# A change to a kernel

A Trainium2 kernel in raw Bass. Each change is traced through the code before it is run; then its result is given, and at the end why.

## The inputs

From the reference program:

~~~python
D_MODEL = 1024
BATCH = 1
SEQ = 256
DEPTH = 2
CHUNK = 64
Q_BLOCK = 128
EPS = 1e-6
HEAD_DIM = 64
FOX_HEADS = 8
FOX_W = FOX_HEADS * HEAD_DIM
SB_HEADS = 8
SB_W = SB_HEADS * HEAD_DIM
MLA_HEADS = 8
MLA_Q_RANK = 384
MLA_KV_RANK = 256
MLA_NOPE = 64
MLA_ROPE = 32
MLA_V = 64
MLA_W = MLA_HEADS * MLA_V
ROPE_BASE = 10000.0
N_BRANCH = 3
D_FF = -(-8 * D_MODEL // (3 * 256)) * 256
SPLIT_WIDTHS = (3 * FOX_W, FOX_HEADS, MLA_Q_RANK, MLA_KV_RANK, MLA_ROPE, 3 * SB_W, N_BRANCH * D_MODEL)
IN_WIDTH = int(sum(SPLIT_WIDTHS))
SPLIT_POINTS = [int(p) for p in np.cumsum(SPLIT_WIDTHS)[:-1]]
GRID_W = 64
CTX_LEN = 256
NEG_INF = -1e30
NA_HEADS = 8
NA_HEAD_DIM = 64
NA_WIDTH = NA_HEADS * NA_HEAD_DIM
NA_KH = 8
NA_KW = 16
SGU_GROUPS = 8
SGU_WIDTH = D_MODEL - NA_WIDTH
SGU_GROUP_DIM = SGU_WIDTH // SGU_GROUPS
SGU_CHUNK = 128
HYB_IN = 3 * NA_WIDTH + 2 * SGU_WIDTH
RET_HEADS = 8
RET_QK_DIM = D_MODEL // RET_HEADS
RET_V_DIM = 2 * RET_QK_DIM
RET_CHUNK = 128
D_FF_2 = 2816
def setup_inputs(seed=0):
    out = dict(first_inputs(seed))
    for name, value in second_inputs(seed + 1).items():
        if name != "x":
            out[name + "_2"] = value
    return out
def setup_inputs(seed=0):
    import zlib
    import numpy as np
    out = dict(_drawn_inputs(seed))
    spreads = {}
    factors = {'b_ada': 3.357,
     'g_mla_q': 8.0,
     'g_mla_kv': 4.997,
     'na_rpb_2': 27.712,
     'ffn_conv_b_2': 5.203,
     'sgu_b_2': 2.843}
    for name, (base, spread) in spreads.items():
        noise = np.random.default_rng([zlib.crc32(name.encode()), seed]).standard_normal(out[name].shape)
        drawn = base * np.exp(spread * noise) if base else spread * noise
        out[name] = __import__('jax').numpy.asarray(drawn.astype(out[name].dtype))
    for name, factor in factors.items():
        out[name] = (out[name] * factor).astype(out[name].dtype)
    return out
~~~

## The kernel

This version passes the check below. Parts that the changes do not touch are left out, as marked.

~~~python
from contextlib import ExitStack
import numpy as np
import concourse.bass as bass
from concourse import mybir
F32 = mybir.dt.float32
F32R = mybir.dt.float32r
BF16 = mybir.dt.bfloat16
I32 = mybir.dt.int32
ACT = mybir.ActivationFunctionType
ALU = mybir.AluOpType
AX = mybir.AxisListType
P = 128
T = 256
D = 1024
KD = D // P
DEPTH = 2
H = 8
DH = 64
W = H * DH
WT = W // P
N_BRANCH = 3
MLA_Q, MLA_KV, ROPE = 384, 256, 32
KQ, KKV = MLA_Q // P, MLA_KV // P
DFF = 2816
FT = DFF // P
EPS = 1e-6
NEG = -1e30
N_ADA = 6 * KD
N_COND = 3
ADA_EARLY = 2 * KD
ADA_SLOTS = 2
LOG_EXP_SET = 6
TILE = P
TILES_PER_PANEL = 8
PANEL = TILES_PER_PANEL * TILE
# ... lines 36 to 41 stand in the diff
PANELS_1 = -(-TILES_1 // TILES_PER_PANEL)
assert PANELS_1 % RING == 0
PAR1 = {}
for _name, _n in (("b_ada", N_ADA), ("g_mix", KD), ("g_ffn", KD), ("g_q", KQ), ("g_kv", KKV), ("b_fox", 1)):
    PAR1[_name] = (sum(n for _, n in PAR1.values()), _n)
N_PAR1 = sum(n for _, n in PAR1.values())
T2 = 2 * T
CONV = 3
GRID, WIN = 64, 16
# ... lines 51 to 58 left out
MISC = {}
for _name, _n in (("g_final", KD), ("gn_g", RVT), ("log_decay", 2 * H)):
    MISC[_name] = (sum(n for _, n in MISC.values()), _n)
N_MISC = sum(n for _, n in MISC.values())
# ... lines 63 to 68 left out
def shape_constants():
# ... lines 70 to 82 left out
    first = np.clip(p % GRID - WIN // 2, 0, GRID - WIN)
# ... lines 84 to 104 left out
def columns(arrays):
    at, out = 0, {}
# ... lines 107 to 122 left out
def tape_block1(i, l):
    w = i["w_in"][l]
    fox, mq, mkv = 3 * W, MLA_Q, MLA_KV
    at = np.cumsum([0, fox, H, mq, mkv, ROPE, 3 * W, 3 * D])
# ... lines 127 to 152 left out
def tape_block2(i, j):
# ... lines 154 to 161 left out
    w, w_out = stationary(i["ffn_w_in_2"][j]), i["ffn_w_out_2"][j]
    for c, (first, last) in enumerate(parts_of(j)):
# ... lines 164 to 182 left out
class Signal:
# ... lines 184 to 190 stand in the diff
    return b if rest == 0 and 0 <= b < N_BRANCH else None
# ... lines 192 to 210 left out
def order_block2():
    def ffn(j):
        o = [f"norm{2 + 2 * j}"]
        for c in range(len(parts_of(j))):
            o += [f"conv{j}_{f}_{n}" for f in made_before(j, c) for n in range(2)]
            o += [f"out{1 + 2 * j}_{c}_{f}" for f in range(KD)]
# ... lines 217 to 230 stand in the diff
    for i in range(H + 3):
# ... lines 232 to 240 left out
def two_blocks(nc, tape, ada_first_in, adas, consts, par1, cond_in, pos_in, x_in, par2_in, misc_in, ctx_in, bias_in,
# ... lines 242 to 245 left out
    ORDER = order_block1()
    GROUP = {name: g for g, name in enumerate(ORDER)}
    ORDER2 = order_block2()
    GROUP2 = {name: g for g, name in enumerate(ORDER2)}
    with ExitStack() as ctx:
        def sb(name, *shape, dt=F32):
            return ctx.enter_context(nc.sbuf_tensor(name, [P, *shape], dt))
        def semaphore(name):
            return ctx.enter_context(nc.semaphore(name))
        def signal(name, per_layer):
            return Signal(semaphore(name), per_layer)
        with nc.sbuf_tensor("ring", [P, RING, PANEL], F32) as ring:
# ... lines 258 to 261 left out
        cst = sb("cst", n_const)
        par1_all = sb("par1_all", DEPTH, N_PAR1)
        par = sb("par", N_PAR1)
        ada_sums = sb("ada_sums", N_ADA, 2)
# ... lines 266 to 270 left out
        par2 = sb("par2", DEPTH, N_PAR2)
        misc = sb("misc", N_MISC)
        gains = sb("gains", 4, 2, KD)
        ada_junk = sb("ada_junk", D, dt=BF16)
        ps = ctx.enter_context(nc.psum_tensor("ps", [P, BANKS, 512], F32))
        WORK = 26232
        with nc.sbuf_tensor("work", [P, WORK + (ADA_SLOTS + N_COND) * D], F32) as work:
# ... lines 278 to 287 left out
        def place(*shape):
            a = -(-taken[0] // ALIGN) * ALIGN
            taken[0] = a + int(np.prod(shape))
            assert taken[0] <= work.shape[1], taken[0]
            return a
        def at(a, *shape):
            return shaped(work[:, a:a + int(np.prod(shape))], shape)
        def at_r(a, *shape):
# ... lines 296 to 298 left out
            with ExitStack() as held:
                if a:
                    held.enter_context(nc.sbuf_tensor(f"before_part{parts[0]}", [P, a], F32))
                t = held.enter_context(nc.sbuf_tensor(f"part{parts[0]}", [P, n], F32R))
            return shaped(t[:, 0:n], shape)
        def carve(*shape):
            return at(place(*shape), *shape)
# ... lines 306 to 315 left out
        def par2_of(j, name, a=0, n=None):
            first, width = PAR2[name]
            return par2[:, j, first + a:first + a + (width if n is None else n)]
        def misc_of(name):
            first, width = MISC[name]
            return misc[:, first:first + width]
        ada_at = WORK
        cond = at(ada_at, N_COND, D)
        ada_slots = at(ada_at + N_COND * D, ADA_SLOTS, D)
        xt = x[:, :, 0:T]
        sq = x[:, :, T:T2]
# ... lines 327 to 350 left out
        rstds = [carve(T), keys[:, 0, 0:T], keys[:, 1, 0:T]]
# ... lines 352 to 357 left out
        ada_first = at(0, ADA_EARLY, D)
# ... lines 359 to 361 left out
        rstd2 = carve(T2)
        ln_sum, ln_var, ln_rstd = carve(4), carve(4), carve(4)
        na_max, na_sum, na_recip = carve(2 * H, 2), carve(2 * H, 2), carve(2 * H, 2)
        U2 = place(2, KD, T2)
# ... lines 366 to 380 stand in the diff
        hidden2 = [carve_pair(HIDDEN_2, T2), pair(BASE2, FT, T)]
        wide_conv = carve(3, 2, T2)
        assert taken[0] <= WIDE_Y
# ... lines 384 to 409 left out
        thin_y = at(DECAY, KD, T)
        late_sq = at(DECAY + 8 * T, KD, T)
        landed = [semaphore(f"panel_landed{s}") for s in range(RING)]
        rounded = semaphore("panel_rounded")
# ... lines 414 to 420 stand in the diff
        prep = signal("prep", 14)
        ada_early = signal("ada_early", ADA_EARLY)
        ADA_LATE = N_ADA - ADA_EARLY
        ada_made = signal("ada_made", ADA_LATE + 2 * ADA_EARLY)
        group_done = signal("group_done", len(ORDER))
        mod_made = signal("mod_made", 5)
        squared = signal("squared", 2 * KD)
        log_mean = signal("log_mean", 4)
        rstd_made = signal("rstd_made", 4)
        scaled = signal("scaled", 2 * KD)
# ... lines 431 to 465 left out
        x_mixed = signal("x_mixed", KD)
        ffn_soft = signal("ffn_soft", 3 * FT)
        ffn_prod = signal("ffn_prod", FT)
# ... lines 469 to 475 stand in the diff
            FREED[f"fox_qk{f}"], FREED[f"sb_qk{f}"] = (qk_made, f), (qk_made, 2 * WT + f)
        for n, branch in enumerate(("fox", "sb", "mla")):
            for b in range(2):
                FREED[f"{branch}_v{b}"] = (v_made, 2 * n + b)
# ... lines 480 to 485 left out
        for s in range(STEPS):
            FREED[f"gate{s}"], FREED[f"pv{s}"] = (gate_soft, 3 * s), (y_made, s)
            FREED[f"score{s}"] = (masked, s) if s < 2 * H else (keep_made, s - 2 * H)
            FREED[f"keys{s}"] = (keys_made, s) if s < 2 * H else (stick_log, s - 2 * H)
# ... lines 490 to 498 stand in the diff
            return group_done(GROUP[name], l)
        NORMS, POSTS = 5, 4
# ... lines 501 to 506 left out
        scaled2 = signal("scaled2", NORMS * KD)
# ... lines 508 to 513 left out
        y2_scaled = signal("y2_scaled", POSTS * KD)
# ... lines 515 to 530 left out
        gelu_made = signal("gelu_made", 4)
# ... lines 532 to 609 left out
        def halves_of(m):
            return ((slice(0, T), 0), (slice(T, T2), 1)) if m < 4 else ((slice(0, T), 0),)
        wide_sq, wide_y = at(WIDE_SQ, KD, T2), at(WIDE_Y, KD, T2)
        SQ_OF = [at(WIDE_SQ, KD, T), at(SGU, KD, T2), wide_sq, wide_sq, late_sq]
        Y_OF = [wide_y, wide_y, thin_y, thin_y]
# ... lines 615 to 626 left out
        READ, READ2 = {}, {}
        block = ctx.enter_context(nc.Block())
        @block.sync
        def _(sp):
# ... lines 631 to 641 left out
        def _(pool):
# ... lines 643 to 648 left out
        def _(pe):
            tile_at = [0]
            base = [0]
            def take(n):
                panel, first = divmod(tile_at[0], TILES_PER_PANEL)
# ... lines 654 to 658 left out
                cols = slice(first * TILE, (first + n) * TILE)
# ... lines 660 to 671 left out
            def stream(dsts, blocks):
                n = len(blocks[0])
                last = []
# ... lines 675 to 688 left out
            with pe.Fori(0, DEPTH) as l:
                base[0] = l * PANELS_1
                uk = pairs(u_r, u_l, KD)
                def open_bank(name):
                    g = GROUP[name]
# ... lines 694 to 699 stand in the diff
                    for k, (sig, n, part) in enumerate(parts):
# ... lines 701 to 708 left out
                def values(branch, src_r, src_l, n_k):
                    names = [f"{branch}_v{b}" for b in range(2)]
                    blocks = [pairs(src_r, src_l, n_k, slice(b * P, (b + 1) * P)) for b in range(2)]
                    for mm in stream([open_bank(n) for n in names], blocks):
                        mm.then_inc(group_done.sem, 1)
                    READ[names[-1]] = tile_at[0] // TILES_PER_PANEL
                pe.wait_ge(loaded["cst"], 16)
# ... lines 716 to 782 left out
                def weighted_values(s):
# ... lines 784 to 792 left out
                    cols = slice(h * DH, (h + 1) * DH)
# ... lines 794 to 819 left out
            def open2(name):
                g = GROUP2[name]
                if g >= BANKS:
                    freed, n = FREED2[ORDER2[g - BANKS]]
# ... lines 824 to 891 left out
            def na_by_keys(n):
                for q in range(2):
                    pe.wait_ge(*na_probs_made(2 * n + q))
                    if q == 0 or n < H:
                        dst = open2(f"na_keys{na_part(n, q)}")
                    for k in range(4 if n < H else 2):
                        c = k * P if n < H else k * T + q * P
                        mm = pe.transpose(dst[:, c:c + P], na_probs[:, n % 3, q, k * P:(k + 1) * P], const("ident"))
                    if q == 1 or n < H:
                        mm.then_inc(group2_done.sem, 1)
            def na_values(n):
                h, r = n % H, slice(64 * (n % 2), 64 * (n % 2) + 64)
                dst = open2(f"na_pv{n}")[r, 0:T]
                pe.wait_ge(*na_keys_made(na_part(n, 1 if n < H else 0)))
                if n == 0:
                    pe.wait_ge(*na_v_made(3))
                ks = range(4) if n < H else range(2)
                for k in ks:
# ... lines 910 to 922 stand in the diff
                project2(f"out0_0_{f}", pairs(branches_r, branches_l, KD))
            stat2("post0", y2_squared, 0, YSQ_OF[0], T2)
            feed_forward2(0)
            assert tile_at[0] == TILES_2[0]
# ... lines 927 to 978 left out
        def _(act):
# ... lines 980 to 988 left out
            def sigmoid(dst, src, sig, n, *l):
                act.activation(dst, src, ACT.Exp, scale=-1.0).then_inc(sig.sem, 1)
                act.wait_ge(*sig(3 * n, *l))
                act.activation(dst, dst, ACT.Ln, bias=1.0).then_inc(sig.sem, 1)
# ... lines 993 to 1000 stand in the diff
            act.dma_start(par2[:, :, :], par2_in).then_inc(loaded["par2"], 16)
            act.dma_start(misc[:, :], misc_in).then_inc(loaded["misc"], 16)
            act.wait_ge(loaded["cond"], 16)
            sigmoid(cond_e, cond, prep_act, 0)
            act.wait_ge(*prep(9))
# ... lines 1006 to 1010 left out
            with act.Fori(0, DEPTH) as l:
                layer = l
                base[0] = l * PANELS_1
                def finished(name):
# ... lines 1015 to 1023 stand in the diff
                        act.activation(u_r[:, k, :], sq[:, k, :], ACT.Identity, bias=mod[:, shift * KD + k, 0:1])\
# ... lines 1025 to 1037 left out
                def load_ada(t):
                    if t >= ADA_SLOTS:
# ... lines 1040 to 1047 stand in the diff
                act.activation(fox_l[0:H, :], bank("fox_f")[0:H, 0:T], ACT.Abs, bias=par_of("b_fox")[0:H, :])\
                    .then_inc(fox_soft.sem, 1)
# ... lines 1050 to 1056 left out
                for f in range(KQ + KKV):
                    act.wait_ge(*done(f"lat{f}", l))
                    act.activation(latent[:, f, :], bank(f"lat{f}")[:, 0:T], ACT.Copy).then_inc(lat_made.sem, 1)
                    act.activation(sq[:, f, :], bank(f"lat{f}")[:, 0:T], ACT.Square).then_inc(lat_sq.sem, 1)
# ... lines 1061 to 1168 left out
                act.activation(dst, dst, ACT.Exp, scale=-0.5).then_inc(rstd2_made.sem, 1)
            def load_ada2(t):
# ... lines 1171 to 1176 stand in the diff
                    act.wait_ge(*ready(k))
                    act.activation(SQ_OF[m][:, k, 0:n], x[:, k, 0:n], ACT.Square).then_inc(squared2.sem, 1)
                inverse_rms2(f"norm{m}", rstd2[:, 0:n])
                if chunk is None:
                    return
                for k in range(KD):
                    act.wait_ge(*scaled2(m * KD + k))
                    for cols, c in halves_of(m):
                        a = act.activation(u2_r[:, k, cols], SQ_OF[m][:, k, cols], ACT.Identity,
                                           bias=mod[:, chunk * KD + k, c:c + 1])
                    a.then_inc(u2_round.sem, 1)
            def outputs(m, c, n_parts):
                for f in range(KD):
# ... lines 1190 to 1192 left out
                    src = bank2(name)[:, 0:n]
                    if c == 0:
                        act.activation(Y_OF[m][:, f, :], src, ACT.Copy).then_inc(y2_copied.sem, 1)
                    if c == n_parts - 1:
                        if c > 0:
                            act.wait_ge(*y2_added((c - 1) * KD + f))
                            src = Y_OF[m][:, f, :]
# ... lines 1200 to 1203 left out
            def feed_forward2(j, beside):
# ... lines 1205 to 1207 left out
                def mids(f):
                    for half in range(2):
                        at = half * FT + f
# ... lines 1211 to 1224 left out
                def round_hidden(f):
                    g = j * FT + f
                    act.wait_ge(*conv_whole(g))
                    if f >= slots:
                        part = [c for c, (a, b) in enumerate(parts_of(j)) if a <= f - slots < b][0]
                        act.wait_ge(*done2(f"out{1 + 2 * j}_{part}_{KD - 1}"))
                    act.activation(h_r[:, f % slots, :], raw[:, f % 2, :], ACT.Copy).then_inc(hidden2_round.sem, 1)
                for c, (first, last) in enumerate(parts_of(j)):
# ... lines 1233 to 1237 left out
                            round_hidden(f - 1)
# ... lines 1239 to 1252 stand in the diff
                act.wait_ge(*done2(f"na_qk{f}"))
# ... lines 1254 to 1259 stand in the diff
                    act.wait_ge(*gelu_made(c - 2))
                act.activation(t, part, ACT.Square).then_inc(gelu_sq.sem, 1)
# ... lines 1262 to 1267 left out
            for half, name in enumerate(("sgu_g", "sgu_u")):
                for f in range(4):
                    act.wait_ge(*done2(f"{name}{f}"))
                    act.activation(sgu_in[:, WT + f if half == 0 else f, :], bank2(f"{name}{f}"), ACT.Copy)\
# ... lines 1272 to 1277 stand in the diff
                    for b in range(4):
                        act.wait_ge(*ln_steps(2 + b))
                        act.activation(sgu_t[:, b // 2, (b % 2) * W:(b % 2 + 1) * W], sgu_in[:, WT + b, :], ACT.Square,
                                       accum_out=ln_var[:, b:b + 1]).then_inc(ln_sq.sem, 1)
                    act.wait_ge(*ln_sq(3))
# ... lines 1283 to 1289 stand in the diff
            for t in range(WT):
                act.wait_ge(*mix_whole(t))
                act.activation(branches_r[:, WT + t, :], mix_t[:, t % 2, :], ACT.Copy).then_inc(mix2_round.sem, 1)
            def na_softmax(n):
                p = na_probs[:, n % 3]
                for q in range(2):
                    if q == 0 or n < H:
# ... lines 1297 to 1300 left out
                        src = bank2(f"na_score{part}")
                        if n < H:
                            act.activation(p[:, q, T:T2], src[:, T:T2], ACT.Copy).then_inc(na_copied.sem, 1)
# ... lines 1304 to 1306 left out
                for q in range(2):
                    act.wait_ge(*na_max_made(na_part(n, q if n < H else 0)))
                    cols = slice(0, T2 if n < H else T)
# ... lines 1310 to 1321 stand in the diff
                        act.wait_ge(*done2(name))
                        if n < H:
                            act.activation(na_keys[:, n % 2, :, q * P:(q + 1) * P],
                                           bank2(name).rearrange("p (k q) -> p k q", k=4), ACT.Copy).then_inc(na_keys_made.sem, 1)
# ... lines 1326 to 1333 stand in the diff
                                   bank2(f"na_pv{n}")[r, 0:T], ACT.Copy).then_inc(na_y_round.sem, 1)
            for t in range(ADA_LATE, ADA_LATE + 4):
                load_ada2(t)
# ... lines 1337 to 1343 left out
            act.dma_start(ret_mask, mask_in).then_inc(loaded["mask"], 16)
            norm_in(3, lambda k: x2_made(KD + k), 0)
            act.wait_ge(*u2_made(3 * KD - 1))
            act.dma_start(ret_dist, dist_in).then_inc(loaded["dist"], 16)
# ... lines 1348 to 1352 left out
            for c in range(4):
                for b in range(4):
                    act.wait_ge(*done2(f"ret_v{c}_{b}"))
# ... lines 1356 to 1415 left out
        def _(dve):
# ... lines 1417 to 1428 left out
            pos, ang, kk = rope_0[:, 0, :], rope_0[:, 1, :], rope_c[:, :]
            dve.wait_ge(loaded["pos"], 16)
            dve.wait_ge(loaded["cst"], 16)
            dve.tensor_copy(rope_s[:, :], pos.bitcast(I32)).then_inc(prep.sem, 1)
            dve.wait_ge(*prep(0))
            dve.tensor_scalar(ang, rope_s[:, :], const("inv_freq"), None, ALU.mult).then_inc(prep.sem, 1)
            dve.wait_ge(*prep(1))
            dve.tensor_scalar(kk, ang, 1.0 / turn, whole, ALU.mult, ALU.add).then_inc(prep.sem, 1)
            dve.wait_ge(*prep(2))
            dve.tensor_scalar(kk, kk, whole, None, ALU.subtract).then_inc(prep.sem, 1)
            for n, part in enumerate((part1, part2, part3)):
                dve.wait_ge(*prep(3 + n))
                dve.scalar_tensor_tensor(ang, kk, -part, ang, ALU.mult, ALU.add).then_inc(prep.sem, 1)
            dve.wait_ge(*prep(6))
# ... lines 1443 to 1462 stand in the diff
                before = const("before").unsqueeze(1).to_broadcast([P, 2, P])
                def diagonals(t):
                    return t.rearrange("p (a b) -> p a b", b=P)[:, 0:3:2, :]
                def ada(t):
# ... lines 1467 to 1474 left out
                def modulation(first, last, n):
                    dve.tensor_tensor(mod[:, first:last, 0], ada_sums[:, first:last, 0], par_of("b_ada")[:, first:last], ALU.add)\
                        .then_inc(mod_made.sem, 1)
                    dve.wait_ge(*mod_made(n, l))
                def gain(dst, g, chunk, n):
                    dve.scalar_tensor_tensor(dst[:, :], mod[:, chunk * KD:(chunk + 1) * KD, 0], 1.0, par_of(g),
# ... lines 1481 to 1490 stand in the diff
                def values(n, branch, dst):
                    for b in range(2):
                        dve.wait_ge(*done(f"{branch}_v{b}", l))
                        dve.tensor_copy(dst[:, b, :], bank(f"{branch}_v{b}")).then_inc(v_made.sem, 1)
                def rotate(n, straight, swapped, dst):
# ... lines 1496 to 1502 left out
                    dve.tensor_tensor(dst, rope_t[:, 0, :], rope_t[:, 1, :], ALU.add).then_inc(rope_made.sem, 1)
                dve.tensor_copy(par[:, :], par1_all[:, bass.ds(l, 1), :].rearrange("p a n -> p (a n)"))\
                    .then_inc(mod_made.sem, 1)
                dve.wait_ge(*mod_made(0, l))
# ... lines 1507 to 1535 left out
                def logits(s):
                    b, h = divmod(s, H)
                    src = bank(f"score{s}")[:, 0:3 * P]
# ... lines 1539 to 1618 left out
                for f in range(KD):
                    dve.wait_ge(*done(f"w_out{f}", l))
                    dve.scalar_tensor_tensor(xt[:, f, :], bank(f"w_out{f}")[:, 0:T], mod[:, 2 * KD + f, 0:1], xt[:, f, :],
                                             ALU.mult, ALU.add).then_inc(x_mixed.sem, 1)
                dve.wait_ge(*rstd_made(3, l))
                dve.wait_ge(*x_mixed(KD - 1, l))
# ... lines 1625 to 1628 left out
                for f in range(FT):
# ... lines 1630 to 1639 left out
                    if f < ADA_EARLY:
                        ada(ADA_LATE + f)
                hidden_rest(FT - 1)
# ... lines 1643 to 1649 stand in the diff
                for c in range(n_cond):
                    n = ada2_last(t) - (n_cond - 1 - c)
# ... lines 1652 to 1657 stand in the diff
                    .then_inc(mod2_made.sem, 1)
                dve.wait_ge(*mod2_made(10 * j + n))
            def gain2(j, n, last):
                chunk = (1, 2, 4, 5)[n]
                for c in range(2):
                    m, g = mod[:, chunk * KD:(chunk + 1) * KD, c], par2_of(j, "norm_g", n * KD, KD)
                    if n % 2 == 0:
                        a = dve.scalar_tensor_tensor(gains[:, n, c, :], m, 1.0, g, ALU.add, ALU.mult)
                    else:
                        a = dve.tensor_tensor(gains[:, n, c, :], m, g, ALU.mult)
                    a.then_inc(mod2_made.sem, 1)
# ... lines 1669 to 1686 stand in the diff
                                                     u2_r[:, k, cols].bitcast(F32), ALU.add, ALU.subtract)
                    a.then_inc(u2_made.sem, 1)
# ... lines 1689 to 1700 stand in the diff
                n, conv, raw = (T2, wide_conv, wide_h) if j == 0 else (T, thin_conv, thin_h)
# ... lines 1702 to 1704 left out
                def taps(f):
                    for half in range(2):
                        g = 2 * (j * FT + f) + half
                        at = half * FT + f
                        src = bank2(f"conv{j}_{f}_{half}")[:, 0:n].rearrange("p (s t) -> p s t", s=spans)
                        dst = conv[:, half, f % 2, :].rearrange("p (s t) -> p s t", s=spans)
                        dve.wait_ge(*conv_mid(g))
                        dve.scalar_tensor_tensor(dst[:, :, 1:T], src[:, :, 0:T - 1], par2_of(j, "conv_w", at, 1),
                                                 dst[:, :, 1:T], ALU.mult, ALU.add).then_inc(conv_left.sem, 1)
                        dve.wait_ge(*conv_left(g))
                        dve.scalar_tensor_tensor(dst[:, :, 0:T - 1], src[:, :, 1:T], par2_of(j, "conv_w", 4 * FT + at, 1),
                                                 dst[:, :, 0:T - 1], ALU.mult, ALU.add).then_inc(conv_made.sem, 1)
# ... lines 1717 to 1733 left out
                for c, (first, last) in enumerate(parts_of(j)):
# ... lines 1735 to 1744 left out
                    if c > 0:
                        for f in range(KD):
                            name, y = f"out{1 + 2 * j}_{c}_{f}", Y_OF[1 + 2 * j][:, f, :]
                            dve.wait_ge(*done2(name))
                            dve.wait_ge(*(y2_copied(KD + f) if c == 1 else y2_added((c - 2) * KD + f)))
# ... lines 1750 to 1756 stand in the diff
            norm_in(1, 0, 0)
            dve.wait_ge(loaded["na"], 16 * 3)
# ... lines 1759 to 1762 left out
            def gelu(c):
                part, t = gelu_part(c), sgu_t[:, c % 2, :]
                dve.wait_ge(*gelu_sq(c))
                dve.tensor_scalar(t, t, 0.044715, 1.0, ALU.mult, ALU.add).then_inc(gelu_poly.sem, 1)
                dve.wait_ge(*gelu_poly(c))
# ... lines 1768 to 1774 stand in the diff
            dve.tensor_reduce(ln_sum, gating, AX.X, ALU.add).then_inc(ln_steps.sem, 1)
            dve.wait_ge(*ln_steps(0))
            dve.tensor_scalar(ln_sum, ln_sum, 1.0 / W, None, ALU.mult).then_inc(ln_steps.sem, 1)
# ... lines 1778 to 1781 left out
            dve.wait_ge(*ln_root(1))
# ... lines 1783 to 1790 stand in the diff
                s = mix_t[:, t % 2, :]
                if t >= 2:
                    dve.wait_ge(*mix2_made(t - 2))
                dve.tensor_tensor(s.rearrange("p (b q) -> p b q", b=4), bank2(f"mix{t}").rearrange("p (b q) -> p b q", b=4),
                                  sgu_b[:, t, :].unsqueeze(1).to_broadcast([P, 4, P]), ALU.add).then_inc(mix_biased.sem, 1)
# ... lines 1796 to 1819 left out
            def na_normalise(n):
                p = na_probs[:, n % 3]
                cols = slice(0, T2 if n < H else T)
                dve.wait_ge(*na_exp(2 * n + 1))
                dve.reciprocal(na_recip[:, n, :], na_sum[:, n, :]).then_inc(na_recips.sem, 1)
                dve.wait_ge(*na_recips(n))
# ... lines 1826 to 1839 stand in the diff
                    rest(branches_l[r, h // 2, cols], bank2(f"na_pv{n}")[r, 0:T], branches_r[r, h // 2, cols])\
                        .then_inc(na_y_made.sem, 1)
            dve.wait_ge(*ada2_made(ada2_last(ADA_LATE - 1)))
            modulation2(0, ADA_EARLY, N_ADA, 3)
# ... lines 1844 to 1855 left out
            dve.wait_ge(*y2_scaled(2 * KD - 1))
            dve.wait_ge(*ada2_made(ada2_last(ADA_LATE + N_ADA - 1)))
# ... lines 1858 to 1931 left out
def kernel(**inputs):
# ... lines 1933 to 1937 left out
    par1 = np.zeros((P, DEPTH, N_PAR1), np.float32)
# ... lines 1939 to 1944 left out
    par2 = np.zeros((P, DEPTH, N_PAR2), np.float32)
# ... lines 1946 to 1950 left out
    misc = np.concatenate([feature_major(i["g_final"]), feature_major(i["ret_gn_g_2"][0]),
# ... lines 1952 to 1981 left out
~~~

## The check

Each version is built for the chip and then run in the instruction-level simulator with its race detector on. The run must end, and the outputs must be finite and agree with the reference within bounds. A version can fail by a data race, a semaphore race, a deadlock, NaN or inf, wrong values, a read of memory that it has not written, or a refusal by the build. The simulator fills memory that was never written with NaN and refuses most reads of bytes that still belong to an earlier tile.

## Change 1, to the kernel above

~~~diff
--- before.py
+++ after.py
@@ -36,6 +36,7 @@
 RING = 7
 BANKS = 8
 SIGMAS = 11
+LAG = 2
 STEPS = N_BRANCH * H
 TILES_1 = (KD + 3 * 4 * KD + KQ * KD + KKV * KD + 2 * KD + 3 * 4 * KD + (4 + 2 + 2) * KQ + 8 * KKV
            + 3 * KD * KD + 3 * KD * WT + KD * KD + 2 * FT * KD + KD * FT)
@@ -184,7 +185,7 @@
     def __init__(self, sem, per_layer):
         self.sem, self.per_layer = sem, per_layer
     def __call__(self, n, layer=0):
-        assert 0 <= n < self.per_layer
+        assert 0 <= n < 2 * self.per_layer
         return self.sem, layer * self.per_layer + n + 1
 def branch_at(i):
     b, rest = divmod(i - H - 2, H)
@@ -217,14 +218,14 @@
         return o + [f"post{1 + 2 * j}"]
     o = ["norm0", "norm1"] + [f"na_qk{f}" for f in range(2 * WT)] + [f"sgu_g{b}" for b in range(4)]
     o += [f"sgu_u{f}" for f in range(WT)] + [f"na_v{b}" for b in range(4)] + [f"mix{t}" for t in range(WT)]
-    for i in range(2 * H + 2):
+    for i in range(2 * H + 3):
         if i < 2 * H:
             o += [f"na_score{2 * i + q}" for q in range(2)] if i < H else [f"na_score{H + i}"]
-        n = i - 1
+        n = i - 2
         if 0 <= n < 2 * H:
             o += [f"na_keys{2 * n + q}" for q in range(2)] if n < H else [f"na_keys{H + n}"]
-        if i >= 2:
-            o.append(f"na_pv{i - 2}")
+        if i >= 3:
+            o.append(f"na_pv{i - 3}")
     o += [f"out0_0_{f}" for f in range(KD)] + ["post0"] + ffn(0)
     o += ["norm3"] + [f"ret_qk{f}" for f in range(2 * H)] + [f"ret_v{c}_{b}" for c in range(4) for b in range(4)]
     o += [f"ret_g{f}" for f in range(RVT)]
@@ -366,15 +367,17 @@
         u2_r, u2_l = pair(U2, KD, T2)
         branches_r, branches_l = u2_r, u2_l
         BASE2 = taken[0]
-        na_qk, na_v = carve(2 * WT, T2), carve(4, W)
+        na_qk = carve(2 * WT, T2)
+        NA_V = place(4, W)
+        na_v = at(NA_V, 4, W)
         sgu_w, sgu_b = carve(H, P), carve(WT, P)
         na_bias = carve(2, H, T)
         SGU = place(2 * WT, T2)
         sgu_in = at(SGU, 2 * WT, T2)
-        sgu_t = ada_slots.rearrange("p a n -> p (a n)").rearrange("p (a n) -> p a n", a=2)
+        sgu_t = at(NA_V, 2, 2 * W)
         assert SGU + 10 * T2 <= WORK
         na_probs, na_keys = at(SGU, 3, 2, T2), at(SGU + 6 * T2, 2, 4, T)
-        mix_t = sgu_t[:, :, 0:T2]
+        mix_t = carve(2, T2)
         WIDE_SQ, WIDE_Y = BASE2, BASE2 + 12 * D
         assert WIDE_Y + KD * T2 <= WORK and BASE2 + 9 * D < SGU
         taken[0] = BASE2
@@ -414,7 +417,7 @@
         parted = semaphore("panel_parted")
         panel_used = semaphore("panel_used")
         ada_landed = [semaphore(f"ada_landed{s}") for s in range(ADA_SLOTS)]
-        loaded = {n: semaphore(f"loaded_{n}") for n in ("cst", "par1", "cond", "ada", "pos", "x", "par2", "misc", "ctx", "na",
+        loaded = {n: semaphore(f"loaded_{n}") for n in ("cst", "par1", "cond", "ada0", "ada1", "ada2", "ada3", "pos", "x", "par2", "misc", "ctx", "na",
                                                         "axial", "dist", "mask")}
         stored = semaphore("stored")
         prep_act = signal("prep_act", 5)
@@ -469,7 +472,7 @@
         ffn_whole = signal("ffn_whole", FT)
         hidden_round = signal("hidden_round", FT)
         hidden_made = signal("hidden_made", FT)
-        x_done = signal("x_done", KD)
+        x_ready = signal("x_ready", KD)
         FREED = {"stat_mix": (log_mean, 0), "fox_f": (fox_low, 0), "k_rope": (rope_mul, 0), "k_swap": (rope_mul, 1),
                  "stat_q": (log_mean, 1), "stat_kv": (log_mean, 2), "stat_ffn": (log_mean, 3)}
         for f in range(2 * WT):
@@ -490,9 +493,11 @@
         for f in range(KD):
             for b in range(3):
                 FREED[f"branch{b}_{f}"] = (gated_made, b * KD + f)
-            FREED[f"w_out{f}"], FREED[f"down{f}"] = (x_mixed, f), (x_done, f)
+            FREED[f"w_out{f}"], FREED[f"down{f}"] = (x_mixed, f), (x_ready, KD + f)
         for f in range(FT):
             FREED[f"ffn_gate{f}"], FREED[f"ffn_up{f}"] = (ffn_prod, f), (ffn_whole, f)
+        LAST_IN_BANK = {GROUP[name] % BANKS: FREED[name] for name in ORDER[-BANKS:]}
+        assert all(freed is x_ready for freed, _ in LAST_IN_BANK.values())
         def bank(name):
             return ps[:, GROUP[name] % BANKS]
         def done(name, l):
@@ -694,6 +699,9 @@
                     if g >= BANKS:
                         freed, n = FREED[ORDER[g - BANKS]]
                         pe.wait_ge(*freed(n, l))
+                    else:
+                        freed, n = LAST_IN_BANK[g]
+                        pe.wait_ge(*freed(n - KD, l))
                     return bank(name)
                 def stat(name, parts):
                     dst = open_bank(name)[:, 0:T]
@@ -910,13 +918,13 @@
                     mm = pe.matmul(dst, lhsT=na_v[:, k if n < H else 2 + k, h * DH:(h + 1) * DH], rhs=na_keys[:, n % 2, k, :],
                                    start=(k == 0), stop=(k == ks[-1]))
                 mm.then_inc(group2_done.sem, 1)
-            for i in range(2 * H + 2):
+            for i in range(2 * H + 3):
                 if i < 2 * H:
                     na_scores(i)
-                if 0 <= i - 1 < 2 * H:
-                    na_by_keys(i - 1)
-                if i >= 2:
-                    na_values(i - 2)
+                if 0 <= i - 2 < 2 * H:
+                    na_by_keys(i - 2)
+                if i >= 3:
+                    na_values(i - 3)
             pe.wait_ge(*na_y_made(2 * H - 1))
             pe.wait_ge(*mix2_made(WT - 1))
             for f in range(KD):
@@ -993,8 +1001,10 @@
                 act.wait_ge(*sig(3 * n + 1, *l))
                 act.activation(dst, dst, ACT.Exp, scale=-1.0).then_inc(sig.sem, 1)
             act.dma_start(cond.rearrange("p a n -> p (a n)"), cond_in.partition_broadcast(P)).then_inc(loaded["cond"], 16)
-            act.dma_start(ada_first, ada_first_in).then_inc(loaded["ada"], 16)
             act.dma_start(xt, x_in).then_inc(loaded["x"], 16)
+            for q in range(4):
+                some = slice(q * ADA_EARLY // 4, (q + 1) * ADA_EARLY // 4)
+                act.dma_start(ada_first[:, some, :], ada_first_in[:, some, :]).then_inc(loaded[f"ada{q}"], 16)
             act.dma_start(cst[:, :], consts).then_inc(loaded["cst"], 16)
             act.dma_start(par1_all[:, :, :], par1).then_inc(loaded["par1"], 16)
             act.dma_start(rope_0[:, 0, :].bitcast(I32), pos_in.partition_broadcast(P)).then_inc(loaded["pos"], 16)
@@ -1015,9 +1025,6 @@
                     act.wait_ge(*done(name, l))
                     if name in READ:
                         round_panels(READ[name] + RING)
-                def squares(src):
-                    for k in range(KD):
-                        act.activation(sq[:, k, :], src[:, k, :], ACT.Square).then_inc(squared.sem, 1)
                 def shifted(n, shift):
                     for k in range(KD):
                         act.wait_ge(*scaled(n * KD + k, l))
@@ -1040,8 +1047,9 @@
                         act.wait_ge(*ada_made(ada_last(t - ADA_SLOTS), l))
                     act.dma_start(ada_slot(t), adas[bass.ds(l * N_ADA + t, 1), :, :].rearrange("a p n -> p (a n)"))\
                         .then_inc(ada_landed[t % ADA_SLOTS], 16)
-                act.wait_ge(*mod_made(2, l))
-                squares(xt)
+                for k in range(KD):
+                    act.wait_ge(*x_ready(k, l))
+                    act.activation(sq[:, k, :], xt[:, k, :], ACT.Square).then_inc(squared.sem, 1)
                 inverse_rms(0, "stat_mix", D)
                 shifted(0, 0)
                 act.wait_ge(*done("fox_f", l))
@@ -1171,6 +1179,9 @@
                 if t >= ADA_SLOTS:
                     act.wait_ge(*ada2_made(ada2_last(t - ADA_SLOTS)))
                 act.dma_start(ada_slot(t), adas[DEPTH * N_ADA + t]).then_inc(ada_landed[t % ADA_SLOTS], 16)
+            def load_ada2_pair(n):
+                load_ada2(2 * n)
+                load_ada2(2 * n + 1)
             def norm_in(m, ready, chunk):
                 n = T if m in (0, 4) else T2
                 for k in range(KD):
@@ -1239,14 +1250,14 @@
                     if last == FT:
                         round_hidden(FT - 1)
                     outputs(1 + 2 * j, c, len(parts_of(j)))
-            act.wait_ge(*x_done(KD - 1, DEPTH - 1))
+            act.wait_ge(*x_ready(KD - 1, DEPTH))
             act.dma_start(x[:, :, T:T2], ctx_in).then_inc(loaded["ctx"], 16)
             act.dma_start(na_bias, bias_in).then_inc(loaded["na"], 16)
             act.dma_start(sgu_w, sgu_w_in).then_inc(loaded["na"], 16)
             act.dma_start(sgu_b, sgu_b_in).then_inc(loaded["na"], 16)
             act.dma_start(rope_c[:, :], axial[:, 0, :]).then_inc(loaded["axial"], 16)
             act.dma_start(rope_s[:, :], axial[:, 1, :]).then_inc(loaded["axial"], 16)
-            norm_in(0, lambda k: x_done(k, DEPTH - 1), None)
+            norm_in(0, lambda k: x_ready(k, DEPTH), None)
             act.wait_ge(loaded["ctx"], 16)
             norm_in(1, lambda k: scaled2(k), 0)
             for f in range(2 * WT):
@@ -1254,6 +1265,7 @@
                 act.activation(na_qk[:, f, :], bank2(f"na_qk{f}"), ACT.Copy, scale=DH ** -0.5 if f < WT else 1.0)\
                     .then_inc(na_qk_made.sem, 1)
                 finished2(f"na_qk{f}")
+                load_ada2_pair(f)
             def gelu(c):
                 part, t = gelu_part(c), sgu_t[:, c % 2, :]
                 if c >= 2:
@@ -1272,6 +1284,7 @@
                         .then_inc(sgu_copied.sem, 1)
                     finished2(f"{name}{f}")
                     if f % 2 == 1:
+                        load_ada2_pair(2 * WT + 2 * half + f // 2)
                         act.wait_ge(*sgu_copied(4 * half + f))
                         gelu(2 * half + f // 2)
                 if half == 0:
@@ -1283,7 +1296,9 @@
                     act.activation(ln_rstd, ln_var, ACT.Ln, scale=1.0 / W, bias=const("eps")).then_inc(ln_root.sem, 1)
                     act.wait_ge(*ln_root(0))
                     act.activation(ln_rstd, ln_rstd, ACT.Exp, scale=-0.5).then_inc(ln_root.sem, 1)
+            act.wait_ge(*gelu_made(3))
             for b in range(4):
+                load_ada2_pair(2 * WT + 4 + b)
                 act.wait_ge(*done2(f"na_v{b}"))
                 act.activation(na_v[:, b, :], bank2(f"na_v{b}"), ACT.Copy).then_inc(na_v_made.sem, 1)
                 finished2(f"na_v{b}")
@@ -1310,12 +1325,10 @@
                     act.activation(p[:, q, cols], p[:, q, cols], ACT.Exp, bias=na_max[:, n, q:q + 1],
                                    accum_out=na_sum[:, n, q:q + 1]).then_inc(na_exp.sem, 1)
             act.wait_ge(*mix2_made(WT - 1))
-            for i in range(2 * H + 2):
+            for i in range(2 * H + 3):
                 if i < 2 * H:
-                    load_ada2(2 * i)
-                    load_ada2(2 * i + 1)
                     na_softmax(i)
-                n = i - 1
+                n = i - 2
                 if 0 <= n < 2 * H:
                     for q in range(2 if n < H else 1):
                         name = f"na_keys{na_part(n, q)}"
@@ -1326,8 +1339,8 @@
                         else:
                             act.activation(na_keys[:, n % 2, 0:2, :], bank2(name).rearrange("p (k q) -> p k q", k=2), ACT.Copy)\
                                 .then_inc(na_keys_made.sem, 1)
-                if i >= 2:
-                    n = i - 2
+                if i >= 3:
+                    n = i - 3
                     h, r = n % H, slice(64 * (n % 2), 64 * (n % 2) + 64)
                     act.wait_ge(*done2(f"na_pv{n}"))
                     act.activation(branches_r[r, h // 2, 0:T] if n < H else branches_r[r, h // 2, T:T2],
@@ -1443,20 +1456,22 @@
             dve.tensor_scalar(pos, ang, 3.1415925, -3.1415925, ALU.min, ALU.max).then_inc(prep.sem, 1)
             dve.wait_ge(*prep(7))
             dve.tensor_scalar(ang, pos, 0.5, None, ALU.mult).then_inc(prep.sem, 1)
-            dve.memset(ada_sums[:, :, :], 0.0).then_inc(prep.sem, 1)
+            dve.memset(ada_sums[:, :, 0:1], 0.0).then_inc(prep.sem, 1)
+            dve.wait_ge(*prep(9))
+            dve.wait_ge(loaded["x"], 16)
+            dve.memset(ada_sums[:, :, 1:2], 0.0).then_inc(x_ready.sem, KD)
             dve.wait_ge(*prep_act(2))
             dve.tensor_tensor(cond, cond, cond_e, ALU.mult).then_inc(prep.sem, 1)
             dve.wait_ge(*prep(10))
             for t in range(ADA_EARLY):
                 ada_product(ada_first[:, t, :], ada_sums[:, t, 0:1], cond[:, 0, :], ada_early,
-                            ada_early(t - 1) if t else None, (loaded["ada"], 16))
+                            ada_early(t - 1) if t else None, (loaded[f"ada{t * 4 // ADA_EARLY}"], 16))
             dve.wait_ge(*prep_act(4))
             dve.tensor_tensor(rope_c[:, :], rope_c[:, :], rope_c[:, :], ALU.mult).then_inc(prep.sem, 1)
             dve.wait_ge(*prep(11))
             dve.tensor_scalar(rope_c[:, :], rope_c[:, :], -2.0, 1.0, ALU.mult, ALU.add).then_inc(prep.sem, 1)
             dve.tensor_scalar(rope_s[:, :], rope_s[:, :], const("rope_sign"), None, ALU.mult).then_inc(prep.sem, 1)
             dve.wait_ge(loaded["par1"], 16)
-            dve.wait_ge(loaded["x"], 16)
             dve.wait_ge(*prep(13))
             dve.wait_ge(*ada_early(ADA_EARLY - 1))
             with dve.Fori(0, DEPTH) as l:
@@ -1481,10 +1496,13 @@
                                              ALU.add, ALU.mult).then_inc(mod_made.sem, 1)
                     dve.wait_ge(*mod_made(n, l))
                 def normalised(n, gain, shift):
-                    for k in range(KD):
-                        dve.scalar_tensor_tensor(sq[:, k, :], xt[:, k, :], gain[:, k:k + 1], rstds[0],
-                                                 ALU.mult, ALU.mult).then_inc(scaled.sem, 1)
-                    for k in range(KD):
+                    for i in range(KD + LAG):
+                        if i < KD:
+                            dve.scalar_tensor_tensor(sq[:, i, :], xt[:, i, :], gain[:, i:i + 1], rstds[0],
+                                                     ALU.mult, ALU.mult).then_inc(scaled.sem, 1)
+                        k = i - LAG
+                        if k < 0:
+                            continue
                         dve.wait_ge(*u_round(n * KD + k, l))
                         dve.scalar_tensor_tensor(u_l[:, k, :], sq[:, k, :], mod[:, shift * KD + k, 0:1],
                                                  u_r[:, k, :].bitcast(F32), ALU.add, ALU.subtract).then_inc(u_made.sem, 1)
@@ -1643,7 +1661,7 @@
                 for f in range(KD):
                     dve.wait_ge(*done(f"down{f}", l))
                     dve.scalar_tensor_tensor(xt[:, f, :], bank(f"down{f}")[:, 0:T], mod[:, 5 * KD + f, 0:1], xt[:, f, :],
-                                             ALU.mult, ALU.add).then_inc(x_done.sem, 1)
+                                             ALU.mult, ALU.add).then_inc(x_ready.sem, 1)
             def ada2(t):
                 landed_t = (ada_landed[t % ADA_SLOTS], DEPTH * (N_ADA // ADA_SLOTS * 16) + 16 * (t // ADA_SLOTS + 1))
                 n_cond = ada2_conds(t)
@@ -1652,6 +1670,9 @@
                     to = (ADA_EARLY + t) % N_ADA
                     ada_product(ada_slot(t), ada_sums[:, to, c:c + 1], cond[:, 1 + c, :], ada2_made,
                                 ada2_made(n - 1) if n else ada_made(ADA_LATE + 2 * ADA_EARLY - 1, DEPTH - 1), landed_t)
+            def ada2_pairs(first, last):
+                for t in range(2 * first, 2 * last):
+                    ada2(t)
             def modulation2(j, first, last, n):
                 dve.tensor_tensor(mod[:, first:last, :], ada_sums[:, first:last, :],
                                   par2_of(j, "b_ada", first, last - first).unsqueeze(2).to_broadcast([P, last - first, 2]), ALU.add)\
@@ -1669,18 +1690,20 @@
                 dve.wait_ge(*mod2_made(10 * j + last))
             def norm_in(m, kind, chunk):
                 dve.wait_ge(*rstd2_made(ROOT[f"norm{m}"]))
-                for k in range(KD):
-                    if m == 0:
+                if m == 0:
+                    for k in range(KD):
                         dve.scalar_tensor_tensor(xt[:, k, :], xt[:, k, :], misc_of("g_final")[:, k:k + 1], rstd2[:, 0:T],
                                                  ALU.mult, ALU.mult).then_inc(scaled2.sem, 1)
+                    return
+                for n in range(KD + LAG):
+                    if n < KD:
+                        for cols, c in halves_of(m):
+                            a = dve.scalar_tensor_tensor(SQ_OF[m][:, n, cols], x[:, n, cols], gains[:, kind, c, n:n + 1],
+                                                         rstd2[:, cols], ALU.mult, ALU.mult)
+                        a.then_inc(scaled2.sem, 1)
+                    k = n - LAG
+                    if k < 0:
                         continue
-                    for cols, c in halves_of(m):
-                        a = dve.scalar_tensor_tensor(SQ_OF[m][:, k, cols], x[:, k, cols], gains[:, kind, c, k:k + 1],
-                                                     rstd2[:, cols], ALU.mult, ALU.mult)
-                    a.then_inc(scaled2.sem, 1)
-                if m == 0:
-                    return
-                for k in range(KD):
                     dve.wait_ge(*u2_round((m - 1) * KD + k))
                     for cols, c in halves_of(m):
                         a = dve.scalar_tensor_tensor(u2_l[:, k, cols], SQ_OF[m][:, k, cols], mod[:, chunk * KD + k, c:c + 1],
@@ -1689,12 +1712,15 @@
             def norm_out(m, kind):
                 n = T2 if m < 2 else T
                 dve.wait_ge(*rstd2_made(ROOT[f"post{m}"]))
-                for k in range(KD):
-                    for cols, c in halves_of(1 if m < 2 else 4):
-                        a = dve.scalar_tensor_tensor(Y_OF[m][:, k, cols], Y_OF[m][:, k, cols], gains[:, kind, c, k:k + 1],
-                                                     rstd2[:, cols], ALU.mult, ALU.mult)
-                    a.then_inc(y2_scaled.sem, 1)
-                for k in range(KD):
+                for i in range(KD + 1):
+                    if i < KD:
+                        for cols, c in halves_of(1 if m < 2 else 4):
+                            a = dve.scalar_tensor_tensor(Y_OF[m][:, i, cols], Y_OF[m][:, i, cols], gains[:, kind, c, i:i + 1],
+                                                         rstd2[:, cols], ALU.mult, ALU.mult)
+                        a.then_inc(y2_scaled.sem, 1)
+                    k = i - 1
+                    if k < 0:
+                        continue
                     dve.wait_ge(*y2_scaled(m * KD + k))
                     dve.tensor_tensor(x[:, k, 0:n], x[:, k, 0:n], Y_OF[m][:, k, :], ALU.add).then_inc(x2_made.sem, 1)
             def feed_forward2(j, beside):
@@ -1750,7 +1776,7 @@
                             dve.tensor_tensor(y, y, bank2(name)[:, 0:n], ALU.add).then_inc(y2_added.sem, 1)
             dve.wait_ge(loaded["misc"], 16)
             dve.wait_ge(loaded["par2"], 16)
-            dve.wait_ge(*x_done(KD - 1, DEPTH - 1))
+            dve.wait_ge(*x_ready(KD - 1, DEPTH))
             modulation2(0, 0, ADA_EARLY, 0)
             gain2(0, 0, 2)
             norm_in(0, None, None)
@@ -1768,7 +1794,9 @@
                 dve.tensor_tensor(t, t, part, ALU.mult).then_inc(gelu_in.sem, 1)
                 dve.wait_ge(*gelu_soft(3 * c + 2))
                 dve.tensor_tensor(part, part, t, ALU.mult).then_inc(gelu_made.sem, 1)
+            ada2_pairs(0, 2 * WT)
             gelu(0)
+            ada2_pairs(2 * WT, 2 * WT + 1)
             gelu(1)
             dve.wait_ge(*gelu_made(1))
             gating = sgu_in[:, WT:2 * WT, :]
@@ -1783,8 +1811,11 @@
             for b in range(4):
                 dve.tensor_scalar(gating[:, b, :], gating[:, b, :], ln_rstd[:, b:b + 1], None, ALU.mult)\
                     .then_inc(ln_made.sem, 1)
+            ada2_pairs(2 * WT + 1, 2 * WT + 2)
             gelu(2)
+            ada2_pairs(2 * WT + 2, 2 * WT + 3)
             gelu(3)
+            ada2_pairs(2 * WT + 3, ADA_LATE // 2)
             for t in range(WT):
                 dve.wait_ge(*done2(f"mix{t}"))
                 dve.wait_ge(*gelu_made(3))
@@ -1826,14 +1857,12 @@
                 for q in range(2):
                     dve.tensor_scalar(p[:, q, cols], p[:, q, cols], na_recip[:, n, q:q + 1], None, ALU.mult)\
                         .then_inc(na_probs_made.sem, 1)
-            for i in range(2 * H + 2):
+            for i in range(2 * H + 3):
                 if i < 2 * H:
                     na_softmax(i)
                     na_normalise(i)
-                    ada2(2 * i)
-                    ada2(2 * i + 1)
-                if i >= 2:
-                    n = i - 2
+                if i >= 3:
+                    n = i - 3
                     h, r = n % H, slice(64 * (n % 2), 64 * (n % 2) + 64)
                     cols = slice(0, T) if n < H else slice(T, T2)
                     dve.wait_ge(*na_y_round(n))
~~~

### Trace

1. The hunks in order.
 - `LAG = 2` is new, and the `Signal` assert widens to `2 * per_layer`.
 - `order_block2`: keys move to lag 2 and pv to lag 3, over 19 trips.
 - `sgu_t` moves from `ada_slots` to `NA_V`; `mix_t` becomes `carve(2, T2)`.
 - `loaded["ada"]` splits into ada0..ada3.
 - `x_done` becomes `x_ready`, with an initial increment of KD; `LAST_IN_BANK` adds waits in `open_bank`.
 - PE, ACT and DVE loops over na take the new lags.
 - ACT: the x load is issued before `ada_first`, which loads in four pieces, and squares wait on `x_ready` instead of `mod_made(2)`.
 - Block 2 ada loads and products move into the na_qk/sgu/na_v phases; ACT gains `gelu_made(3)` before na_v.
 - DVE: the memset is split, and `normalised`, `norm_in` and `norm_out` are software-pipelined.

2. `x_ready` counts. The memset adds 8 and each layer adds 8, giving 8, 16, 24. `x_ready(k, l)` waits for 8l+k+1: layer 0 waits 1..8, layer 1 waits 9..16, which are layer 0's down stores. `x_ready(KD-1, DEPTH)` waits 24, the exact total. The freed entry `(x_ready, KD+f)` gives 8l+8+f+1, which is down f of layer l. Its index, at most 15, passes the widened assert. The counts hold.

3. Does layer 0 read x too early? `dve.wait_ge(loaded["x"], 16)` precedes the memset that increments `x_ready`, so ACT and PE inherit the load's completion. That memset covers column 1 only; column 0 is closed by `prep(9)` before the first `ada_product`. Column 1 is written again much later by DVE. The memset reaches that point through `x_ready` to ACT, `squared` to PE, and the rstd wait back to DVE, so it is ordered. Prep indices still end at 13: memset 9, cond 10, rope 11, 12, 13. One point remains: the increment is 8 on a compute instruction, whereas the Trainium skill's overview speaks of compute semaphores by 1. No printed line enforces that, and all waits are `ge`; a small refusal risk stays.

4. `LAST_IN_BANK`: the last eight groups are expected to be down0..7, which the new assert tests by signal. For g<8 the wait is `x_ready(f, l)`: in layer 0 at most 8, in layer 1 at most 16, both made by DVE without needing layer l's PE work. No cycle.

5. What did `mod_made(2)` protect? In layer 1, `sq` was last read by DVE or PE work before down f, so `x_ready` covers it. `shifted` waits `scaled`, which follows the gain on DVE, so the `mod` reads are safe. In layer 0 it also held ACT until all early products were done. `ada_first = at(0, ADA_EARLY, D)` occupies work 0..16383. ACT can now write `rstds[0]` while those pieces load. Is `rstds[0]` below 16384? Its carve follows lines 327-350, left out, which hold the block 1 buffers. The offset is not printed. No printed line shows an overlap.

6. The `ada_first` pieces: q covers t=4q..4q+3 and DVE waits `t * 4 // 16`: t=0 uses ada0, t=7 ada1, t=15 ada3. Each semaphore receives one 16. This closes. Removing `squares` leaves no printed caller.

7. Space in block 2: `NA_V` is 4*512=2048 elements, equal to `sgu_t` at 2*1024. `mix_t` lies at SGU+4096..SGU+5120, ending exactly where `SGU + 10 * T2 <= WORK` ends. It overlaps `na_keys` slot 1, also SGU+4096..5120. ACT writes keys only after `act.wait_ge(*mix2_made(WT - 1))`, after the last `mix_t` read. `sgu_t` against `na_v`: ACT waits `gelu_made(3)`, DVE's last read of t, before the first `na_v` copy; the ln squares are earlier ACT writes, closed by `ln_sq(3)`. Closed.

8. Ada loads: ACT pairs 0..7 (na_qk), 8, 9 (sgu_g), 10, 11 (sgu_u), 12..15 (na_v) make 32 tiles = ADA_LATE. DVE pairs: 0..7, gelu0, 8, gelu1, ln, 9, gelu2, 10, gelu3, 11..15.
 - Pair 8 on ACT needs products 14, 15, made before DVE's gelu(0).
 - Pair 9 needs pair 8, after gelu(0), whose ACT half is already issued.
 - Pair 10 needs pair 9 after ln, whose ACT half is done.
 - Pair 11 needs pair 10, after gelu(2).
 - Pair 12 needs pair 11, after gelu(3).
 No cycle. Each slot has one load in flight, guarded by `ada2_made(t-2)`; slots 0 and 1 follow the `x_ready` wait of 24, after block 1's last product. The scratch that used these slots has moved away.

9. The na pipeline. ORDER2 and PE agree: scores i, keys i-2, pv i-3; i=2 makes keys of 0, i=3 pv 0, i=17 keys of 15, i=18 pv 15. Banks at i=3: S6 reuses S0, S7 S1, K2 S2, K3 S3, P0 S4, all processed by softmax of 0..2. Middle trip i: keys reuse pv(i-5) and score0(i-1), and pv reuses score1(i-1); all are freed by ACT/DVE trips i-1 or earlier. At i=8, S16 reuses K8, K13 P3 and P5 S14; at i=10, S18 reuses S16 and P7 K13. None waits on a later event.

10. Three `na_probs` slots: softmax(i) overwrites slot i-3. Is its transpose done? PE runs by_keys(i-3) in trip i-1, before scores(i); matmuls complete in program order per the skill's tensor engine page, so `done2` of score i covers it for ACT and DVE. `na_keys` slot n%2 is rewritten at ACT trip n+2, after its `done2(na_pv n-2)` wait in trip n+1. Both close.

11. DVE pipelining. `normalised`: trips 0..9; trip 2 first waits `u_round` for k=0, whose `scaled` was made in trip 0; trip 9 finishes k=7. `norm_in` is the same, with index (m-1)*KD+k. `norm_out`: trip i scales i and adds i-1, and `x2_made` now arrives sooner, so ACT may square x while DVE still scales Y. The squares go to BASE2..+4096 against Y at BASE2+12288, or DECAY+2048 against DECAY with size 2048: disjoint. `rstd2` is rewritten only after all eight squares, after the last scale. Safe.

12. Weighing: counts, banks, slots and moved scratch all close. The riskiest new access is ACT's early write of `rstds[0]` beside `ada_first`, whose offset is not printed; the riskiest printed one is `na_v` over `sgu_t`, closed by `act.wait_ge(*gelu_made(3))`. The expectation is a pass, with some doubt for that placement and the increment by 8.

Verdict before the run: it passes the check (chance of passing: 82 in 100).

### Result

The version passed the check.

## Why change 1 passed

A near version failed with a data race:

~~~text
PsumBankConflict: PSUM bank conflict (core 0): PE WRITE(ps) and the earlier DVE READ(ps) both use PSUM bank 0, partitions 0-31, and nothing orders them: the earlier instruction is DVE instruction #448 and engine PE is only synchronized with DVE instructions through #442.
[cut]
~~~

From that version to this one:

~~~diff
--- before.py
+++ after.py
@@ -497,4 +497,6 @@
         for f in range(FT):
             FREED[f"ffn_gate{f}"], FREED[f"ffn_up{f}"] = (ffn_prod, f), (ffn_whole, f)
+        LAST_IN_BANK = {GROUP[name] % BANKS: FREED[name] for name in ORDER[-BANKS:]}
+        assert all(freed is x_ready for freed, _ in LAST_IN_BANK.values())
         def bank(name):
             return ps[:, GROUP[name] % BANKS]
@@ -698,4 +700,7 @@
                         freed, n = FREED[ORDER[g - BANKS]]
                         pe.wait_ge(*freed(n, l))
+                    else:
+                        freed, n = LAST_IN_BANK[g]
+                        pe.wait_ge(*freed(n - KD, l))
                     return bank(name)
                 def stat(name, parts):
~~~

The easiest place to break is the layer boundary in PSUM. Before the change, `act.wait_ge(*mod_made(2, l))` held every square until DVE had run past all of the previous layer's down reads, so PE's first statistic came after them. The change drops that wait: ACT now squares tile k after `x_ready(k, l)`. In layer 1, k=0 needs only 9, which is the read of `down0`. `open_bank` had no wait for groups below `BANKS`, while bank 0 may last have held a later down group.

The near version lacks only `LAST_IN_BANK`, its assert and the `else` branch. Its message has PE writing bank 0 while DVE read #448 is unordered, with PE synchronized only through #442. The pair is likely PE's first group of layer 1 and a later `down` read; the message names neither. In the passing version `pe.wait_ge(*freed(n - KD, l))` waits for the increment of that bank's last reader: KD+f shifted back by KD gives 8l+f+1. In layer 0 this is at most 8, met by the memset's increment of KD, so nothing deadlocks.

The deciding rule is the message's, and the Trainium skill's PSUM page agrees: two engines must not touch one bank and quadrant at once.

The trace in hindsight. The forecast was right. Step 4 decided it: it recounted the new bank waits at no more than 8 and 16 and found no cycle. It did not say why they are needed, and step 5, asking what `mod_made(2)` had protected, named `sq` and `mod` but not the PSUM banks. Step 4's down0..7 as last groups and step 5's place for `rstds[0]` rested on left-out lines. The pass settles both doubts for this build and simulator: no race over `ada_first` was reported, and the increment by 8 was accepted. Neither was run on a chip.

To carry over. When a coarse wait between loop trips is replaced by per-tile waits, check what else it ordered, here the first PSUM banks of the next trip, whose last reader may be a later tile than the one waited for.
